# A change to a kernel

A Trainium2 kernel in raw Bass. Each change is traced through the code before it is run; then its result is given, and at the end why.

## The inputs

From the reference program:

~~~python
D_MODEL = 1024
BATCH = 1
SEQ = 256
DEPTH = 2
N_A = DEPTH // 2
N_B = DEPTH - N_A
CONV_W = 3
D_FF = 2816
N_HEADS = 16
N_KV_GROUPS = 4
HPG = N_HEADS // N_KV_GROUPS
HEAD_DIM = 64
CMP_LEN = 32
CMP_STRIDE = 16
CMP_HIDDEN = 128
SLC_LEN = 64
N_SEL = 16
WINDOW = 512
Q_BLOCK = 128
BAND = WINDOW + Q_BLOCK
N_BUCKETS = 32
MAX_DISTANCE = 128
N_KV_SLOTS = 6
EPS = 1e-6
NEG = -1e30
kernel_name = 'yoco_shortconv_nsa_hybrid'
_drawn_inputs = setup_inputs
def setup_inputs(seed: int = 0) -> dict:
    key = jax.random.key(seed)
    k = jax.random.split(key, 20)
    def nrm(kk, shape, scale):
        return jax.random.normal(kk, shape, jnp.float32) * scale
    def gain(kk, shape):
        return 1.0 + 0.02 * jax.random.normal(kk, shape, jnp.float32)
    d, f, hd = D_MODEL, D_FF, N_HEADS * HEAD_DIM
    return {
        'x': nrm(k[0], (BATCH, SEQ, d), 1.0),
        'mix_norm': gain(k[1], (DEPTH, d)),
        'a_w_in': nrm(k[2], (N_A, d, 3 * d), d ** -0.5),
        'a_conv': nrm(k[3], (N_A, CONV_W, d), CONV_W ** -0.5),
        'a_w_out': nrm(k[4], (N_A, d, d), d ** -0.5),
        'ffn_norm': gain(k[5], (DEPTH, d)),
        'ffn_up': nrm(k[6], (DEPTH, d, 2 * f), d ** -0.5),
        'ffn_conv': nrm(k[7], (DEPTH, CONV_W, 2 * f), CONV_W ** -0.5),
        'ffn_down': nrm(k[8], (DEPTH, f, d), f ** -0.5),
        'kv_norm': gain(k[9], (d,)),
        'w_kv': nrm(k[10], (d, N_KV_SLOTS * N_KV_GROUPS * HEAD_DIM), d ** -0.5),
        'cmp_pe': nrm(k[11], (2, CMP_LEN, HEAD_DIM), 0.1),
        'cmp_w1': nrm(k[12], (2, CMP_LEN * HEAD_DIM, CMP_HIDDEN), (CMP_LEN * HEAD_DIM) ** -0.5),
        'cmp_b1': nrm(k[13], (2, CMP_HIDDEN), 0.02),
        'cmp_w2': nrm(k[14], (2, CMP_HIDDEN, HEAD_DIM), CMP_HIDDEN ** -0.5),
        'b_w_qg': nrm(k[15], (N_B, d, hd + 3 * N_HEADS), d ** -0.5),
        'b_w_o': nrm(k[16], (N_B, hd, d), hd ** -0.5),
        'rel_bias': nrm(k[17], (N_BUCKETS, N_HEADS), 0.5),
        'final_norm': gain(k[18], (d,)),
    }
def setup_inputs(seed=0):
    import zlib
    import numpy as np
    out = dict(_drawn_inputs(seed))
    spreads = {}
    factors = {'ffn_norm': 3.358, 'kv_norm': 8.0, 'cmp_pe': 11.04, 'cmp_b1': 47.85, 'final_norm': 8.418}
    for name, (base, spread) in spreads.items():
        noise = np.random.default_rng([zlib.crc32(name.encode()), seed]).standard_normal(out[name].shape)
        drawn = base * np.exp(spread * noise) if base else spread * noise
        out[name] = jnp.asarray(drawn.astype(out[name].dtype))
    for name, factor in factors.items():
        out[name] = (out[name] * factor).astype(out[name].dtype)
    return out
~~~

## The kernel

This version passes the check below. Parts that the changes do not touch are left out, as marked.

~~~python
import math
from contextlib import ExitStack
import numpy as np
import concourse.bass as bass
from concourse import mybir
ALU = mybir.AluOpType
ACT = mybir.ActivationFunctionType
F32 = mybir.dt.float32
F32R = mybir.dt.float32r
P = 128
D = 1024
T = 256
KT = D // P
F = 2816
FU = F // P
AU = D // P
HEADS = 16
GROUPS = 4
HPG = HEADS // GROUPS
HD = 64
CL, CS = 32, 16
NC = (T - CL) // CS + 1
BUCKETS = 32
MAXD = 128
EPS = 1e-6
NEG = -1e30
PW = 1024
PAR = {}
_at = 0
for _name, _n in (("gains", 6 * KT), ("a_taps", 3 * AU), ("f_taps", 2 * 2 * FU * 3), ("pe", 2 * 16),
                  ("b1", 2), ("w2", 2 * HD)):
    PAR[_name] = _at
    _at += _n
NPAR = _at
GAIN = {"mix0": 0, "ffn0": 1, "kv": 2, "mix1": 3, "ffn1": 4, "final": 5}
B_ORDER = ([("cmp", t) for t in range(4)] + [("key", t) for t in range(4)] + [("val", t) for t in range(4)]
           + [("w1", 0), ("gate", 0), ("w1", 1), ("q", 0), ("w1", 2), ("q", 1), ("w1", 3)] + [("q", t) for t in range(2, 8)]
           + [("o", t) for t in range(8)])
NB = len(B_ORDER)
UP_SLOTS, DOWN_SLOTS = 6, 3
AHEAD = 6
O_FIRST = B_ORDER.index(("o", 0))
Q_BEFORE = 5
Q_ROUND = {1: 5, 4: 6, 7: 7}
def q_index(t):
    return B_ORDER.index(("q", t))
NC0 = (P - CL) // CS + 1
def plan_pieces():
    order = [("a", "up", u, c) for u in range(AU) for c in range(3)]
    order += [("f0", "up", u, c) for u in range(FU) for c in range(2)]
    order += [("b", "up", b, 0) for b in range(NB)]
    order += [("f1", "up", u, c) for u in range(FU) for c in range(2)]
    downs = [("a", "down", u, 0) for u in range(AU)] + [("f0", "down", u, 0) for u in range(FU)]
    downs += [("f1", "down", u, 0) for u in range(FU)]
    table = {}
    for keys in (order, downs):
        used, turns = {}, {}
        for n, key in enumerate(keys):
            st, kind, u, c = key
            if kind == "up":
                slot = {"a": 3 * (u % 2) + c, "b": (u + 2) % 6}.get(st, 2 * (u % 3) + c)
            else:
                slot = UP_SLOTS + (u % 2 if st == "a" else u % 3)
            turns[slot] = turns.get(slot, 0) + 1
            table[key] = dict(n=n, slot=slot, turn=turns[slot], prev=used.get(slot))
            used[slot] = n
    return table
def bucket_of(dist):
    half = BUCKETS // 2
    if dist < half:
        return dist
    large = half + int(np.float32(np.log(np.float32(dist) / np.float32(half))) / np.float32(math.log(MAXD / half))
                       * np.float32(BUCKETS - half))
    return min(large, BUCKETS - 1)
def one_hot_of_distances():
    hot = np.zeros((BUCKETS + 1, 512), np.float32)
    for m in range(511):
        hot[bucket_of(255 - m) if m <= 255 else BUCKETS, m] = 1.0
    return hot
def build(nc, xT, par, hot, rel, a_up, a_down, f_up, f_down, b_up, b_down, scratch, out):
    piece = plan_pieces()
    ctx = ExitStack()
    with ctx:
        def sb(name, shape, dt=F32):
            return ctx.enter_context(nc.sbuf_tensor(name, shape, dt))
        def sem(name):
            return ctx.enter_context(nc.semaphore(name))
# ... lines 88 to 91 left out
        gq_lo = sb("gq_lo", [P, KT, T], F32R)
        w_hi = sb("w_hi", [P, UP_SLOTS + DOWN_SLOTS, PW], F32R)
        w_lo = sb("w_lo", [P, UP_SLOTS + DOWN_SLOTS, PW], F32R)
        staged = sb("staged", [P, UP_SLOTS + 1, PW])
        bias = sb("bias", [P, HEADS, T])
        y = sb("y", [P, 2, 16 * 4 * NC], F32R)
# ... lines 98 to 103 left out
        eps = sb("eps", [P, 1])
        small = sb("small", [P, 320])
        work = sb("work", [P, 8560])
        def part(at, n, rows=P):
            return work[0:rows, at:at + n]
# ... lines 109 to 120 left out
        NS = 800
# ... lines 122 to 134 left out
        tiny = sb("tiny", [P, 1])
        bank = [ctx.enter_context(nc.psum_tensor(f"bank{i}", [P, 512], F32)) for i in range(8)]
# ... lines 137 to 163 left out
        NORM = {"a": 0, "f0": 1, "b": 2, "f1": 3, "end": 4}
        GAIN_OF = {"a": "mix0", "f0": "ffn0", "b": "kv", "f1": "ffn1"}
        LAST_PIECE = {"f0": (used_down, piece[("a", "down", AU - 1, 0)]["n"]), "b": (used_down, piece[("f0", "down", FU - 1, 0)]["n"]),
                      "f1": (used_up, piece[("b", "up", NB - 1, 0)]["n"]), "end": (used_down, piece[("f1", "down", FU - 1, 0)]["n"])}
        RSTD_AT = {"a": 2, "f0": 3, "b": 5, "f1": 6, "end": 7}
        def looped(i):
            return not isinstance(i, int)
        ROUNDS = 6
        def gain(name, kt):
            at = PAR["gains"] + GAIN[name] * KT + kt
            return params[:, at:at + 1]
        def tap(st, c, i, k, ring, which):
            if st == "a":
                at = PAR["a_taps"] + 3 * k + which + 3 * ring * i
            else:
                at = PAR["f_taps"] + 3 * ((int(st[1]) * 2 + c) * FU + k) + which + 3 * ring * i
            return params[:, bass.ds(at, 1)]
        def piece_of(st, kind, k, c):
            return piece[(st, kind, k, c)]
        def before(q, st, kind):
            if st[0] == "f" and kind == "down":
                return max(-1 if q["prev"] is None else q["prev"], q["n"] - DOWN_SLOTS)
            return q["prev"]
        def stride(st, kind):
            return {"a": {"up": 6, "down": 2}}.get(st, {"up": 6, "down": 3})[kind]
        blocks = [y[:], gx[:, :, 0:16 * 4 * NC]]
        hidden = [bank[6], bank[3]]
        def pair_bank(b):
            return bank[b // 2 % 3][:, b % 2 * T:(b % 2 + 1) * T]
        def q_bank(t):
            return bank[{0: 1, 1: 0, 2: 2}.get(t, 7)][:, 0:T]
        block = ctx.enter_context(nc.Block())
        @block.sync
        def _(sp):
            def load(st, kind, k, c, i=0):
                q = piece_of(st, kind, k, c)
                move = stride(st, kind) * i
                ring = 2 if st == "a" else 3
                s = min(q["slot"], UP_SLOTS)
                if kind == "up":
                    if q["prev"] is not None:
                        sp.wait_ge(lo_up, q["prev"] + 1 + move)
                elif q["n"] > 0:
                    sp.wait_ge(lo_down, q["n"] + move)
                unit = k + ring * i
                if st == "a":
                    src = a_up[unit, c] if kind == "up" else a_down[unit]
                elif st == "b":
                    src = b_up[k] if k < O_FIRST else b_down[k - O_FIRST]
                else:
                    src = f_up[int(st[1]), unit, c] if kind == "up" else f_down[int(st[1]), unit]
                n = 8 * 3 * HEADS if st == "b" and B_ORDER[k][0] == "gate" else PW
                sp.dma_start(staged[:, s, 0:n], src[:, 0:n]).then_inc(landed[s], 16)
            def ups(st, k, i=0):
                for c in range(3 if st == "a" else 2):
                    load(st, "up", k, c, i)
            ups("a", 0)
            ups("a", 1)
            load("a", "down", 0, 0)
            with sp.Fori(0, AU // 2 - 1) as i:
                for k in (2, 3):
                    ups("a", k, i)
                    load("a", "down", k - 1, 0, i)
            load("a", "down", AU - 1, 0)
            for st in ("f0", "f1"):
                ups(st, 0)
                load(st, "down", 0, 0)
                ups(st, 1)
                ups(st, 2)
                with sp.Fori(0, ROUNDS) as i:
                    for k in (3, 4, 5):
                        ups(st, k, i)
                        load(st, "down", k - 2, 0, i)
                ups(st, FU - 1)
                for k in range(FU - 3, FU):
                    load(st, "down", k, 0)
                if st == "f0":
                    for b in range(NB):
                        load("b", "up", b, 0)
            for b in range(4):
                sp.wait_ge(out_done, 2 * b + 2)
                sp.dma_start(out[:, 2 * b:2 * b + 2, :], x[:, 2 * b:2 * b + 2, :]).then_inc(stored, 16)
            sp.wait_ge(stored, 64)
        @block.gpsimd
        def _(pool):
            nc.gpsimd.memset(ones[:], 1.0).then_inc(consts_done, 1)
            nc.gpsimd.memset(ident[:], 0.0).then_inc(consts_done, 1)
            nc.gpsimd.memset(eps[:], EPS).then_inc(consts_done, 1)
            nc.gpsimd.memset(rowmask[:], 1.0).then_inc(consts_done, 1)
            pool.wait_ge(consts_done, 4)
            nc.gpsimd.affine_select(out=ident[:], in_=ident[:], compare_op=ALU.not_equal, fill=1.0, base=0,
                                    pattern=[[-1, P]], channel_multiplier=1).then_inc(consts_done, 1)
            nc.gpsimd.affine_select(out=rowmask[:], in_=rowmask[:], compare_op=ALU.is_ge, fill=0.0, base=P - CL,
                                    pattern=[[0, 1]], channel_multiplier=-1).then_inc(consts_done, 1)
            def norm(st):
                k = NORM[st]
                for b in range(1, 3):
                    pool.wait_ge(squared, 4 * k + b + 1)
                    if b > 1:
                        pool.wait_ge(summed, 2 * k + 1)
                    total = sumsq[:].rearrange("p h t -> p (h t)")
                    nc.gpsimd.tensor_tensor(total, total, squares[:, b % 2, :], ALU.add).then_inc(summed, 1)
            def pads(n):
                nc.gpsimd.memset(shifted[:, :, :, 0:2], 0.0).then_inc(padded, 1)
            pads(0)
            norm("a")
            pool.wait_ge(rows_copied, 1)
            pool.dma_start(scratch, rows_sb).then_inc(rows_stored, 16)
            pool.wait_ge(rows_stored, 16)
            diagonals = bass.AP(tensor=scratch.tensor, offset=0, ap=[[1, P], [384, HEADS], [1, T]])
            pool.dma_start(bias[:], diagonals).then_inc(bias_landed, 16)
            norm("f0")
            norm("b")
            for j in range(2):
                pool.wait_ge(tokens_shifted, j + 1)
                if j:
                    pool.wait_ge(block_lo_done, 1)
                tok, pe_j = tokens[:, j, 0, 0:1], params[:, PAR["pe"] + 16 * j:PAR["pe"] + 16 * j + 16]
                tok = bass.AP(tensor=tok.tensor, offset=tok.offset, ap=[tok.ap[0], [2, 16], [T, GROUPS], [CS, NC]])
                pe_j = pe_j.unsqueeze(2).unsqueeze(3).to_broadcast([P, 16, GROUPS, NC])
                nc.gpsimd.tensor_tensor(block_in.rearrange("p (i g c) -> p i g c", i=16, g=GROUPS), tok, pe_j,
                                        ALU.add).then_inc(block_done, 1)
                pool.wait_ge(block_hi_done, j + 1)
                nc.gpsimd.tensor_tensor(blocks[j][:, 1, :], block_in, blocks[j][:, 0, :].bitcast(F32),
                                        ALU.subtract).then_inc(block_lo_done, 1)
            pool.wait_ge(block_lo_done, 2)
            nc.gpsimd.memset(soft[:, :, NC0:NC], 0.0).then_inc(zeroed, 1)
            for e in range(HEADS):
                pool.wait_ge(weighted, e + 1)
                for n in NARROW:
                    at, w = SPANS[n]
                    q = nc.gpsimd.tensor_scalar(soft[:, e % 3, at:at + w], soft[:, e % 3, at:at + w],
                                                stats[:, e % 3, 18 + n:19 + n], None, ALU.mult)
                q.then_inc(normed, 1)
            pool.wait_ge(headed, HEADS)
            pads(1)
            norm("f1")
            norm("end")
        @block.scalar
        def _(act):
# ... lines 304 to 306 left out
            for b in range(4):
                act.dma_start(x[:, 2 * b:2 * b + 2, :], xT[:, 2 * b:2 * b + 2, :]).then_inc(x_landed[b], 16)
            def lead(st, kind, k, c, i=0):
                q = piece_of(st, kind, k, c)
                move = stride(st, kind) * i
                s = min(q["slot"], UP_SLOTS)
                hi, used = (hi_up, used_up) if kind == "up" else (hi_down, used_down)
                if kind == "up":
                    act.wait_ge(landed[s], 16 * q["turn"] + 16 * i)
                else:
                    act.wait_ge(landed[s], 16 * (q["n"] + 1) + 16 * move)
                last = before(q, st, kind)
                if last is not None and last >= 0:
                    act.wait_ge(used, last + 1 + move)
                n = 8 * 3 * HEADS if st == "b" and B_ORDER[k][0] == "gate" else PW
                nc.scalar.activation(w_hi[:, q["slot"], 0:n], staged[:, s, 0:n], ACT.Copy).then_inc(hi, 1)
            def norm(st, first=False, meanwhile=()):
                k = NORM[st]
                for b in range(4):
                    if first:
                        act.wait_ge(x_landed[b], 16)
                    else:
                        act.wait_ge(x_new, 4 * (k - 1) + b + 1)
                    if first and b == 0:
                        act.wait_ge(par_landed, 16)
                    if st != "end":
                        for kt in (2 * b, 2 * b + 1):
                            nc.scalar.activation(gx_hi[:, kt, :], x[:, kt, :], ACT.Copy,
                                                 scale=gain(GAIN_OF[st], kt)).then_inc(gx_hi_done, 1)
                    if b == 3:
                        act.wait_ge(summed, 2 * k + 1)
                    dst = sumsq[:].rearrange("p h t -> p (h t)") if b == 0 else squares[:, b % 2, :]
                    nc.scalar.activation(dst, x[:, 2 * b:2 * b + 2, :].rearrange("p k t -> p (k t)"),
                                         ACT.Square).then_inc(squared, 1)
                nc.scalar.activation(tiny[:, 0:1], eps[:], ACT.Sqrt)
                for q in meanwhile:
                    lead(*q)
                act.wait_ge(norm_summed, k + 1)
                q = nc.scalar.activation(deviation, bank[3][:, 0:T], ACT.Sqrt, bias=eps[:], scale=1.0 / D)
                if st == "b":
                    q = nc.scalar.activation(rstd_t[:, 2:4], bank[3][:, T:T + 2], ACT.Sqrt, bias=eps[:], scale=1.0 / D)
                q.then_inc(deviated, 1)
            def step(st, k, ahead, i=0):
                ring = 2 if st == "a" else 3
                r = k % ring
                u = k + ring * i
                early, middle, late = ahead
                for q in early:
                    lead(*q)
                for c in range(1 if st == "a" else 2):
                    if c == 0:
                        act.wait_ge(scaled[st], u + 1)
                    nc.scalar.activation(conv[:, r, c, :], shifted[:, r, c, 2:2 + T], ACT.Copy,
                                         scale=tap(st, c, i, k, ring, 2)).then_inc(tapped[st], 1)
                for q in middle:
                    lead(*q)
                if st != "a":
                    act.wait_ge(convolved[st], 4 * u + 3)
                    nc.scalar.activation(conv[:, r, 0, :], conv[:, r, 0, :], ACT.Silu).then_inc(silued[st], 1)
                act.wait_ge(y_done[st], u + 1)
                q = piece_of(st, "down", k, 0)
                back = {"a": 2, "f0": 3, "f1": 3}[st]
                if k >= back or looped(i):
                    act.wait_ge(used_down, q["n"] - back + 1 + stride(st, "down") * i)
                nc.scalar.activation(y_hi[:, r * T:(r + 1) * T], conv[:, r, 1, :], ACT.Copy).then_inc(y_hi_done[st], 1)
                for q in late:
                    lead(*q)
            def stage(st, nxt):
                if st == "a":
                    step(st, 0, AHEAD_A(0))
                    step(st, 1, AHEAD_A(1))
                    with act.Fori(0, 2) as i:
                        for k in (2, 3):
                            step(st, k, AHEAD_A(k, i), i)
                else:
                    step(st, 0, ([(st, "down", 1, 0)], [], []))
                    with act.Fori(0, ROUNDS) as i:
                        for k in (1, 2, 3):
                            step(st, k, AHEAD_F(st, k, i), i)
                    step(st, 19, AHEAD_F(st, 19))
                units = AU if st == "a" else FU
                step(st, units - 2, (nxt[0][0:1], nxt[0][1:2], [(st, "down", units - 1, 0)]))
                step(st, units - 1, ([], [], nxt[1]))
            lead("a", "up", 0, 0)
            norm("a", first=True, meanwhile=START_A)
            stage("a", [UPS("f0", 0), UPS("f0", 1)])
            norm("f0", meanwhile=UPS("f0", 2))
            lead("f0", "down", 0, 0)
            stage("f0", [B_PIECES(0, 2), B_PIECES(2, 4)])
            norm("b", meanwhile=B_PIECES(4, 6))
            for kt in range(KT):
                nc.scalar.activation(gq_hi[:, kt, :], x[:, kt, :], ACT.Copy, scale=gain("mix1", kt)).then_inc(gq_hi_done, 1)
            UB = piece[("b", "up", 0, 0)]["n"]
            for b, (what, t) in enumerate(B_ORDER):
                if b in (2, 4):
                    j = b // 2 - 1
                    act.wait_ge(b_evacuated, 2 * j + 2)
                    nc.scalar.activation(tokens[HD:P, j, :, 0:T - 1], tokens[0:HD, j, :, 1:T], ACT.Copy).then_inc(tokens_shifted, 1)
                if b in (6, 12):
                    j = 0 if b == 6 else 1
                    act.wait_ge(block_done, j + 1)
# ... lines 408 to 418 left out
                if (what, t) == ("q", 2):
                    act.wait_ge(gelu_step, 3)
                    nc.scalar.activation(gelu[:, 3, :], gelu[:, 2, :], ACT.Tanh, scale=math.sqrt(2 / math.pi)).then_inc(gelu_tanh, 1)
                lead("b", "up", b + AHEAD, 0)
                if (what, t) == ("q", Q_BEFORE - 1):
                    break
            for e in range(HEADS + 4):
# ... lines 426 to 436 left out
                                                 bias=stats[:, e % 3, 6 + n:7 + n], accum_out=stats[:, e % 3, 12 + n:13 + n])
                    q.then_inc(exped, 1)
                if 2 <= e < HEADS + 2:
                    h = e - 2
                    act.wait_ge(turned0, h + 1)
                    if h >= 2:
                        act.wait_ge(headed, h - 1)
                    nc.scalar.activation(probsT[:, h % 2, 0:512], bank[4][:], ACT.Copy).then_inc(probs0, 1)
                if e in Q_ROUND:
                    lead("b", "up", q_index(Q_ROUND[e]) + AHEAD, 0)
            for q in WHILE_O:
                lead(*q)
            norm("f1", meanwhile=UPS("f1", 2))
            lead("f1", "down", 0, 0)
            stage("f1", [[], []])
            norm("end")
        @block.vector
        def _(dve):
            def rest(st, kind, k, c, i=0):
                q = piece_of(st, kind, k, c)
                move = stride(st, kind) * i
                s = min(q["slot"], UP_SLOTS)
                hi, lo = (hi_up, lo_up) if kind == "up" else (hi_down, lo_down)
                dve.wait_ge(hi, q["n"] + 1 + move)
                n = 8 * 3 * HEADS if st == "b" and B_ORDER[k][0] == "gate" else PW
                nc.vector.tensor_tensor(w_lo[:, q["slot"], 0:n], staged[:, s, 0:n], w_hi[:, q["slot"], 0:n].bitcast(F32),
                                        ALU.subtract).then_inc(lo, 1)
            def norm(st, first=False, meanwhile=()):
                k = NORM[st]
                def residual(b):
                    if b < 3:
                        dve.wait_ge(acc_done, 3 * (k - 1) + b + 1)
                    else:
                        done, n = LAST_PIECE[st]
                        dve.wait_ge(done, n + 1)
                    xb = x[:, 2 * b:2 * b + 2, :].rearrange("p k t -> p (k t)")
                    nc.vector.tensor_tensor(xb, xb, bank[4 + b][:], ALU.add).then_inc(x_new, 1)
                if not first:
                    residual(0)
                    residual(1)
                for b in range(4):
                    if st != "end":
                        for kt in (2 * b, 2 * b + 1):
                            dve.wait_ge(gx_hi_done, 8 * k + kt + 1)
                            if first:
                                dve.wait_ge(par_landed, 16)
                                dve.wait_ge(x_landed[b], 16)
                            nc.vector.scalar_tensor_tensor(gx_lo[:, kt, :], x[:, kt, :], gain(GAIN_OF[st], kt),
                                                           gx_hi[:, kt, :].bitcast(F32), ALU.mult, ALU.subtract).then_inc(gx_lo_done, 1)
                    if not first and b < 2:
                        residual(b + 2)
                for q in meanwhile:
                    rest(*q)
                dve.wait_ge(deviated, k + 1)
                nc.vector.reciprocal(rstd[:], deviation).then_inc(rstd_done, 1)
                if st == "a":
                    dve.wait_ge(rstd_done, 1)
                    nc.vector.tensor_tensor(rstd2, rstd[:], rstd[:], ALU.mult).then_inc(rstd_done, 1)
                elif st == "b":
                    nc.vector.reciprocal(rstd_t[:, 0:2], rstd_t[:, 2:4]).then_inc(rstd_done, 1)
                dve.wait_ge(rstd_done, RSTD_AT[st])
            def step(st, k, ahead, i=0):
                ring = 2 if st == "a" else 3
                r = k % ring
                u = k + ring * i
                early, middle, late = ahead
                last = piece_of(st, "up", k, 2 if st == "a" else 1)
                dve.wait_ge(used_up, last["n"] + 1 + stride(st, "up") * i)
                if st == "a":
                    nc.vector.tensor_tensor(shifted[:, r, 1, 2:2 + T], bank[2 * r][:, 0:T], rstd[:], ALU.mult)
                    nc.vector.tensor_tensor(conv[:, r, 1, :], bank[2 * r][:, T:2 * T], rstd2, ALU.mult).then_inc(convolved[st], 1)
                    dve.wait_ge(convolved[st], 3 * u + 1)
                    nc.vector.tensor_tensor(shifted[:, r, 0, 2:2 + T], bank[2 * r + 1][:, 0:T], conv[:, r, 1, :],
                                            ALU.mult).then_inc(scaled[st], 1)
                    halves, per, off = 1, 3, 1
                else:
                    nc.vector.tensor_tensor(shifted[:, r, :, 2:2 + T], bank[r][:].rearrange("p (c t) -> p c t", c=2),
                                            rstd[:].unsqueeze(1).to_broadcast([P, 2, T]), ALU.mult).then_inc(scaled[st], 1)
                    halves, per, off = 2, 4, 0
                for q in early:
                    rest(*q)
                for c in range(halves):
                    dve.wait_ge(tapped[st], halves * u + c + 1)
                    nc.vector.scalar_tensor_tensor(conv[:, r, c, :], shifted[:, r, c, 1:1 + T], tap(st, c, i, k, ring, 1),
                                                   conv[:, r, c, :], ALU.mult, ALU.add).then_inc(convolved[st], 1)
                for c in range(halves):
                    dve.wait_ge(convolved[st], per * u + off + c + 1)
                    nc.vector.scalar_tensor_tensor(conv[:, r, c, :], shifted[:, r, c, 0:T], tap(st, c, i, k, ring, 0),
                                                   conv[:, r, c, :], ALU.mult, ALU.add).then_inc(convolved[st], 1)
                for q in middle:
                    rest(*q)
                dve.wait_ge(convolved[st], per * u + per)
                if st == "a":
                    nc.vector.tensor_tensor(conv[:, r, 1, :], conv[:, r, 0, :], shifted[:, r, 1, 2:2 + T],
                                            ALU.mult).then_inc(y_done[st], 1)
                else:
                    dve.wait_ge(silued[st], u + 1)
                    nc.vector.tensor_tensor(conv[:, r, 1, :], conv[:, r, 0, :], conv[:, r, 1, :],
                                            ALU.mult).then_inc(y_done[st], 1)
                dve.wait_ge(y_hi_done[st], u + 1)
                nc.vector.tensor_tensor(y_lo[:, r * T:(r + 1) * T], conv[:, r, 1, :], y_hi[:, r * T:(r + 1) * T].bitcast(F32),
                                        ALU.subtract).then_inc(y_lo_done[st], 1)
                for q in late:
                    rest(*q)
            def stage(st, nxt):
                if st == "a":
                    step(st, 0, AHEAD_A(0))
                    step(st, 1, AHEAD_A(1))
                    with dve.Fori(0, 2) as i:
                        for k in (2, 3):
                            step(st, k, AHEAD_A(k, i), i)
                else:
                    step(st, 0, ([(st, "down", 1, 0)], [], []))
                    with dve.Fori(0, ROUNDS) as i:
                        for k in (1, 2, 3):
                            step(st, k, AHEAD_F(st, k, i), i)
                    step(st, 19, AHEAD_F(st, 19))
                units = AU if st == "a" else FU
                step(st, units - 2, (nxt[0][0:1], nxt[0][1:2], [(st, "down", units - 1, 0)]))
                step(st, units - 1, ([], [], nxt[1]))
            nc.vector.memset(table_sb[BUCKETS:BUCKETS + 1, :], NEG).then_inc(table_done, 1)
            dve.wait_ge(rows_done, 1)
            nc.vector.tensor_copy(rows_sb, bank[4][0:HEADS, 0:384]).then_inc(rows_copied, 1)
            rest("a", "up", 0, 0)
            norm("a", first=True, meanwhile=START_A)
            dve.wait_ge(padded, 1)
            stage("a", [UPS("f0", 0), UPS("f0", 1)])
            norm("f0", meanwhile=UPS("f0", 2))
            rest("f0", "down", 0, 0)
            stage("f0", [B_PIECES(0, 2), B_PIECES(2, 4)])
            norm("b", meanwhile=B_PIECES(4, 6))
            UB = piece[("b", "up", 0, 0)]["n"]
            def query(t):
                dve.wait_ge(used_up, UB + q_index(t) + 1)
                nc.vector.scalar_tensor_tensor(backwards(qT[:, t, :]), q_bank(t).rearrange("p (k t) -> p k t", k=2), HD ** -0.5,
                                               rstd[:].rearrange("p (k t) -> p k t", k=2), ALU.mult, ALU.mult).then_inc(b_evacuated, 1)
            for b, (what, t) in enumerate(B_ORDER):
                if what in ("cmp", "key"):
                    dve.wait_ge(used_up, UB + b // 2 * 2 + 2)
                    src = pair_bank(b)
                if what == "cmp":
                    j, a = t // 2, t % 2
# ... lines 579 to 581 left out
                    q.then_inc(b_evacuated, 1)
                elif what == "key":
                    nc.vector.tensor_tensor(keysT[:, t % 2, t // 2, :], src, rstd[:], ALU.mult).then_inc(b_evacuated, 1)
                if what == "key":
# ... lines 586 to 602 left out
                if (what, t) == ("w1", 2):
# ... lines 604 to 610 left out
                    first = gate[:, 0, 0:3 * HEADS:3]
                    nc.vector.tensor_scalar(first, first, rowmask[:], None, ALU.mult).then_inc(gate_done, 1)
                z, a1, a2, th, hid = (gelu[:, n, :] for n in range(5))
                if (what, t) == ("w1", 3):
# ... lines 615 to 638 left out
            for e in range(HEADS + 4):
# ... lines 640 to 656 left out
                if e - 1 in Q_ROUND:
                    query(Q_ROUND[e - 1])
                    rest("b", "up", q_index(Q_ROUND[e - 1]) + AHEAD, 0)
                if e >= 5 and e % 2 == 1:
                    i = (e - 5) // 2
# ... lines 662 to 677 left out
                        q = nc.vector.tensor_scalar(soft[:, r, at:at + w], soft[:, r, at:at + w], stats[:, r, 18 + n:19 + n],
                                                    None, ALU.mult)
                    q.then_inc(normed_far, 1)
                if 2 <= e < HEADS + 2:
                    g = e - 2
                    dve.wait_ge(turned1, g + 1)
                    if g >= 2:
                        dve.wait_ge(headed, g - 1)
                    nc.vector.tensor_copy(probsT[:, g % 2, 512:768], bank[5][:, 0:T])
                    nc.vector.tensor_copy(probsT[0:NC, g % 2, 768:1024], bank[5][0:NC, T:2 * T]).then_inc(probs1, 1)
            for q in WHILE_O:
                rest(*q)
            norm("f1", meanwhile=UPS("f1", 2))
            rest("f1", "down", 0, 0)
            dve.wait_ge(padded, 2)
            stage("f1", [[], []])
            norm("end")
            for kt in range(KT):
                nc.vector.scalar_tensor_tensor(x[:, kt, :], x[:, kt, :], gain("final", kt), rstd[:], ALU.mult,
                                               ALU.mult).then_inc(out_done, 1)
        @block.tensor
        def _(pe):
            def three(out_ap, whi, wlo, xhi, xlo, start, stop):
                nc.tensor.matmul(out_ap, whi, xhi, start=start, stop=False, skip_group_check=True)
                nc.tensor.matmul(out_ap, whi, xlo, start=False, stop=False, skip_group_check=True)
                return nc.tensor.matmul(out_ap, wlo, xhi, start=False, stop=stop, skip_group_check=True)
            def product(q, dst, xh, xl, first, move=0, fresh=None, hi_sem=None):
                s = q["slot"]
                pe.wait_ge(lo_up, q["n"] + 1 + move)
                for kt in range(KT):
                    if fresh is not None:
                        pe.wait_ge(fresh, hi_sem + kt + 1)
                    mm = three(dst, w_hi[:, s, kt * P:kt * P + P], w_lo[:, s, kt * P:kt * P + P],
                               xh[:, kt, :], xl[:, kt, :], first and kt == 0, kt == KT - 1)
                mm.then_inc(used_up, 1)
            def up_place(st, k, c):
                if st == "a":
                    b, half = 2 * (k % 2) + c // 2, c % 2
                else:
                    b, half = k % 3, c
                return bank[b][:, half * T:(half + 1) * T], half == 0
            def up(st, k, i=0):
                fresh = (gx_lo_done, 8 * NORM[st]) if k == 0 else (None, None)
                ring = 2 if st == "a" else 3
                if k >= ring:
                    pe.wait_ge(scaled[st], k - ring + 1 + ring * i)
                move = stride(st, "up") * i
                for c in range(3 if st == "a" else 2):
                    dst, first = up_place(st, k, c)
                    product(piece_of(st, "up", k, c), dst, gx_hi, gx_lo, first, move, *fresh)
            def together(st, todo):
                for q, dst, first in todo:
                    pe.wait_ge(lo_up, q["n"] + 1)
                for kt in range(KT):
                    pe.wait_ge(gx_lo_done, 8 * NORM[st] + kt + 1)
                    if kt == KT - 1:
                        norm(st)
                    for q, dst, first in todo:
                        s = q["slot"]
                        mm = three(dst, w_hi[:, s, kt * P:kt * P + P], w_lo[:, s, kt * P:kt * P + P], gx_hi[:, kt, :],
                                   gx_lo[:, kt, :], first and kt == 0, kt == KT - 1)
                        if kt == KT - 1:
                            mm.then_inc(used_up, 1)
            def share(first, last, s, yh, yl):
                for m in range(KT):
                    mm = three(bank[4 + m // 2][:, (m % 2) * T:(m % 2 + 1) * T], w_hi[:, s, m * P:m * P + P],
                               w_lo[:, s, m * P:m * P + P], yh, yl, first and m % 2 == 0, last)
                    if last and m in (1, 3, 5):
                        mm.then_inc(acc_done, 1)
                return mm
            def down(st, k, i=0):
                ring = 2 if st == "a" else 3
                r = k % ring
                q = piece_of(st, "down", k, 0)
                pe.wait_ge(y_lo_done[st], k + 1 + ring * i)
                pe.wait_ge(lo_down, q["n"] + 1 + stride(st, "down") * i)
                first = not looped(i) and k == 0
                last = not looped(i) and k == (AU if st == "a" else FU) - 1
                share(first, last, q["slot"], y_hi[:, r * T:(r + 1) * T], y_lo[:, r * T:(r + 1) * T]).then_inc(used_down, 1)
            def norm(st):
                k = NORM[st]
                pe.wait_ge(summed, 2 * k + 2)
                pe.wait_ge(squared, 4 * k + 4)
                if k == 0:
                    pe.wait_ge(consts_done, 6)
                parts = [sumsq[:, 0, :], sumsq[:, 1, :], squares[:, 1, 0:T], squares[:, 1, T:2 * T]]
                for h, sq in enumerate(parts):
                    mm = nc.tensor.matmul(bank[3][:, 0:T], ones[:], sq, start=h == 0, stop=h == 3, skip_group_check=True)
                if st == "b":
                    for t in range(2):
                        for h, sq in enumerate(parts):
                            mm = nc.tensor.matmul(bank[3][:, T + t:T + t + 1], sq[:, t * P:t * P + P], ones[:, 0:1],
                                                  start=False, stop=h == 3, skip_group_check=True)
                mm.then_inc(norm_summed, 1)
            def stage(st):
                if st == "a":
                    up(st, 0)
                    norm(st)
                    pe.wait_ge(deviated, 1)
                    up(st, 1)
                    down(st, 0)
                    with pe.Fori(0, AU // 2 - 1) as i:
                        for k in (2, 3):
                            up(st, k, i)
                            down(st, k - 1, i)
                    down(st, AU - 1)
                else:
                    together(st, [(piece_of(st, "up", k, c), *up_place(st, k, c)) for k in range(2) for c in range(2)])
                    up(st, 2)
                    down(st, 0)
                    with pe.Fori(0, ROUNDS) as i:
                        for k in (3, 4, 5):
                            up(st, k, i)
                            down(st, k - 2, i)
                    up(st, FU - 1)
                    for k in range(FU - 3, FU):
                        down(st, k)
            pe.wait_ge(hot_landed, 32)
            pe.wait_ge(table_done, 1)
            nc.tensor.matmul(bank[4][0:HEADS, 0:384], table_sb, hot_sb[:, 0:384], start=True, stop=True).then_inc(rows_done, 1)
            stage("a")
            stage("f0")
            UB = piece[("b", "up", 0, 0)]["n"]
            def queries(t):
                if t == 3:
                    pe.wait_ge(gate_done, 1)
                elif t > 3:
                    pe.wait_ge(b_evacuated, 8 + t)
                product(piece_of("b", "up", q_index(t), 0), q_bank(t), gq_hi, gq_lo, True)
            def compressed():
                pe.wait_ge(hidden_done, 1)
                hid = gelu[:, 4, :]
                w2 = params[:, PAR["w2"]:PAR["w2"] + 2 * HD]
                nc.tensor.matmul(bank[6][0:HD, 128:188], w2[:, 0:HD], hid[:, 0:60], start=True, stop=True)
                for g in range(GROUPS):
                    mm = nc.tensor.matmul(bank[6][0:NC, 256 + HD * g:256 + HD * g + HD], hid[:, 60 + NC * g:60 + NC * g + NC],
                                          w2[:, HD:2 * HD], start=True, stop=True)
                mm.then_inc(cmp_mm, 1)
# ... lines 816 to 925 left out
            for i in range(8):
                q = piece_of("b", "up", O_FIRST + i, 0)
                pe.wait_ge(lo_up, q["n"] + 1)
                share(i == 0, i == 7, q["slot"], gx_hi[:, i, :], gx_lo[:, i, :]).then_inc(used_up, 1)
            stage("f1")
            norm("end")
SPANS = [(0, NC0), (16, NC), (32, P), (32 + P, T), (32 + P + T, P), (32 + 2 * P + T, T)]
NARROW, WIDE = (0, 1, 2, 4), (3, 5)
def head_of(e):
    i, p = e // 2, e % 2
    return (2 * (i // HPG) + p) * HPG + i % HPG
def backwards(ap):
    return ap.rearrange("p (k t) -> p k t", k=2)[:, :, ::-1]
def UPS(st, k, i=0):
    return [(st, "up", k, c, i) for c in range(3 if st == "a" else 2)]
def B_PIECES(a, b):
    return [("b", "up", k, 0) for k in range(a, b)]
def AHEAD_A(k, i=0):
    up = UPS("a", k + 2, i)
    return up[:1], up[1:], [("a", "down", k + 1, 0, i)]
def AHEAD_F(st, k, i=0):
    up = UPS(st, k + 2, i)
    return up[:1], up[1:], [(st, "down", k + 1, 0, i)]
START_A = UPS("a", 0)[1:] + UPS("a", 1) + [("a", "down", 0, 0)]
WHILE_O = B_PIECES(NB - 2, NB) + UPS("f1", 0) + UPS("f1", 1)
def kernel(x, mix_norm, a_w_in, a_conv, a_w_out, ffn_norm, ffn_up, ffn_conv, ffn_down, kv_norm, w_kv, cmp_pe,
           cmp_w1, cmp_b1, cmp_w2, b_w_qg, b_w_o, rel_bias, final_norm):
    import concourse.bacc as bacc
    from concourse.bass_utils import run_bass_kernel_spmd as run
    c = lambda a: np.ascontiguousarray(np.asarray(a))
    tiles = lambda w, n: c(np.asarray(w).reshape(KT, P, n, P).transpose(2, 1, 0, 3)).reshape(n, P, PW)
    feat = lambda v: np.asarray(v).reshape(-1, P).T
    hd = HEADS * HD
    gains = np.concatenate([feat(v) for v in (mix_norm[0], ffn_norm[0], kv_norm, mix_norm[1], ffn_norm[1], final_norm)], 1)
    a_taps = np.asarray(a_conv)[0].reshape(3, AU, P).transpose(2, 1, 0).reshape(P, -1)
    f_taps = np.asarray(ffn_conv).reshape(2, 3, 2 * FU, P).transpose(3, 0, 2, 1).reshape(P, -1)
    pe = np.asarray(cmp_pe).reshape(2, 16, P).transpose(2, 0, 1).reshape(P, -1)
    w2 = np.asarray(cmp_w2).transpose(1, 0, 2).reshape(P, -1)
    par = np.concatenate([gains, a_taps, f_taps, pe, np.asarray(cmp_b1).T, w2], 1)
    a_up = tiles(np.asarray(a_w_in)[0], 3 * AU).reshape(3, AU, P, PW).transpose(1, 0, 2, 3)
    f_up = np.stack([tiles(w, 2 * FU).reshape(2, FU, P, PW).transpose(1, 0, 2, 3) for w in np.asarray(ffn_up)])
    kv = np.asarray(w_kv).reshape(D, 6, GROUPS * HD)
    kv_tiles = lambda s: list(tiles(kv[:, s], 2))
    val = np.concatenate([kv[:, 3], kv[:, 5]], 1).reshape(4, 2, P, 512).transpose(0, 2, 1, 3).reshape(4, P, PW)
    w1 = np.asarray(cmp_w1).reshape(2, 2, 8, P, P).transpose(0, 1, 3, 2, 4).reshape(4, P, PW)
    qg = np.asarray(b_w_qg)[0]
    heads = [head_of(e) for e in range(HEADS)]
    q = tiles(qg[:, :hd].reshape(D, HEADS, HD)[:, heads].reshape(D, hd), 8)
    g = np.zeros((P, PW), qg.dtype)
    g[:, :8 * 3 * HEADS] = qg[:, hd:].reshape(KT, P, 3 * HEADS).transpose(1, 0, 2).reshape(P, -1)
    sets = {"cmp": kv_tiles(0) + kv_tiles(1), "key": kv_tiles(2) + kv_tiles(4), "val": list(val), "w1": list(w1),
            "gate": [g], "q": list(q)}
    b_up = np.stack([sets[what][t] for what, t in B_ORDER[:O_FIRST]])
    b_down = np.asarray(b_w_o)[0].reshape(HEADS, HD, D)[heads].reshape(8, P, PW)
    arrays = {
        "xT": np.asarray(x)[0].T.reshape(KT, P, T).transpose(1, 0, 2), "par": par, "hot": one_hot_of_distances(),
        "rel": rel_bias, "a_up": a_up, "a_down": np.asarray(a_w_out)[0].reshape(AU, P, PW), "f_up": f_up,
        "f_down": np.asarray(ffn_down).reshape(2, FU, P, PW), "b_up": b_up, "b_down": b_down,
    }
    arrays = {k: c(v) for k, v in arrays.items()}
    nc = bacc.Bacc("TRN2", target_bir_lowering=False, num_devices=1)
    args = [nc.dram_tensor(f"in_{k}", v.shape, F32, kind="ExternalInput").ap() for k, v in arrays.items()]
    scratch = nc.dram_tensor("bias_rows", [HEADS, 384], F32, kind="Internal").ap()
    out = nc.dram_tensor("out", (P, KT, T), F32, kind="ExternalOutput").ap()
    build(nc, *args, scratch, out)
    r = run(nc, [{f"in_{k}": v for k, v in arrays.items()}], core_ids=[0])
    return c(r.results[0]["out"].transpose(2, 1, 0)).reshape(1, T, D)
~~~

## The check

Each version is built for the chip and then run in the instruction-level simulator with its race detector on. The run must end, and the outputs must be finite and agree with the reference within bounds. A version can fail by a data race, a semaphore race, a deadlock, NaN or inf, wrong values, a read of memory that it has not written, or a refusal by the build. The simulator fills memory that was never written with NaN and refuses most reads of bytes that still belong to an earlier tile.

## Change 1, to the kernel above

~~~diff
--- before.py
+++ after.py
@@ -60,7 +60,7 @@
             if kind == "up":
                 slot = {"a": 3 * (u % 2) + c, "b": (u + 2) % 6}.get(st, 2 * (u % 3) + c)
             else:
-                slot = UP_SLOTS + (u % 2 if st == "a" else u % 3)
+                slot = UP_SLOTS + (u % 3 if st != "a" else 2 if u == AU - 1 else u % 2)
             turns[slot] = turns.get(slot, 0) + 1
             table[key] = dict(n=n, slot=slot, turn=turns[slot], prev=used.get(slot))
             used[slot] = n
@@ -217,29 +217,38 @@
             def ups(st, k, i=0):
                 for c in range(3 if st == "a" else 2):
                     load(st, "up", k, c, i)
+            def b_pieces(first, last):
+                for b in range(first, last):
+                    load("b", "up", b, 0)
             ups("a", 0)
             ups("a", 1)
-            load("a", "down", 0, 0)
             with sp.Fori(0, AU // 2 - 1) as i:
                 for k in (2, 3):
                     ups("a", k, i)
-                    load("a", "down", k - 1, 0, i)
+                    load("a", "down", k - 2, 0, i)
+            ups("f0", 0)
+            load("a", "down", AU - 2, 0)
+            ups("f0", 1)
             load("a", "down", AU - 1, 0)
             for st in ("f0", "f1"):
-                ups(st, 0)
                 load(st, "down", 0, 0)
-                ups(st, 1)
                 ups(st, 2)
+                load(st, "down", 1, 0)
                 with sp.Fori(0, ROUNDS) as i:
                     for k in (3, 4, 5):
                         ups(st, k, i)
-                        load(st, "down", k - 2, 0, i)
+                        load(st, "down", k - 1, 0, i)
                 ups(st, FU - 1)
-                for k in range(FU - 3, FU):
-                    load(st, "down", k, 0)
                 if st == "f0":
-                    for b in range(NB):
-                        load("b", "up", b, 0)
+                    b_pieces(0, 4)
+                load(st, "down", FU - 2, 0)
+                if st == "f0":
+                    b_pieces(4, 6)
+                load(st, "down", FU - 1, 0)
+                if st == "f0":
+                    b_pieces(6, NB)
+                    ups("f1", 0)
+                    ups("f1", 1)
             for b in range(4):
                 sp.wait_ge(out_done, 2 * b + 2)
                 sp.dma_start(out[:, 2 * b:2 * b + 2, :], x[:, 2 * b:2 * b + 2, :]).then_inc(stored, 16)
@@ -346,6 +355,8 @@
                 if st == "b":
                     q = nc.scalar.activation(rstd_t[:, 2:4], bank[3][:, T:T + 2], ACT.Sqrt, bias=eps[:], scale=1.0 / D)
                 q.then_inc(deviated, 1)
+                if st[0] == "f":
+                    nc.scalar.activation(tiny[:, 0:1], eps[:], ACT.Silu)
             def step(st, k, ahead, i=0):
                 ring = 2 if st == "a" else 3
                 r = k % ring
@@ -378,21 +389,22 @@
                     with act.Fori(0, 2) as i:
                         for k in (2, 3):
                             step(st, k, AHEAD_A(k, i), i)
+                    step(st, AU - 2, (nxt[0:1], nxt[1:2], [("a", "down", AU - 2, 0), ("a", "down", AU - 1, 0)] + nxt[2:3]))
+                    step(st, AU - 1, ([], nxt[3:], []))
                 else:
-                    step(st, 0, ([(st, "down", 1, 0)], [], []))
+                    step(st, 0, NOTHING)
                     with act.Fori(0, ROUNDS) as i:
                         for k in (1, 2, 3):
                             step(st, k, AHEAD_F(st, k, i), i)
-                    step(st, 19, AHEAD_F(st, 19))
-                units = AU if st == "a" else FU
-                step(st, units - 2, (nxt[0][0:1], nxt[0][1:2], [(st, "down", units - 1, 0)]))
-                step(st, units - 1, ([], [], nxt[1]))
+                    early, middle, late = AHEAD_F(st, FU - 3)
+                    step(st, FU - 3, (early, middle, late + nxt[0:1]))
+                    step(st, FU - 2, (nxt[1:2], nxt[2:3], [(st, "down", FU - 1, 0)] + nxt[3:]))
+                    step(st, FU - 1, NOTHING)
             lead("a", "up", 0, 0)
             norm("a", first=True, meanwhile=START_A)
-            stage("a", [UPS("f0", 0), UPS("f0", 1)])
-            norm("f0", meanwhile=UPS("f0", 2))
-            lead("f0", "down", 0, 0)
-            stage("f0", [B_PIECES(0, 2), B_PIECES(2, 4)])
+            stage("a", UPS("f0", 0) + UPS("f0", 1))
+            norm("f0", meanwhile=SOON("f0"))
+            stage("f0", B_PIECES(0, 4))
             norm("b", meanwhile=B_PIECES(4, 6))
             for kt in range(KT):
                 nc.scalar.activation(gq_hi[:, kt, :], x[:, kt, :], ACT.Copy, scale=gain("mix1", kt)).then_inc(gq_hi_done, 1)
@@ -446,9 +458,8 @@
                     lead("b", "up", q_index(Q_ROUND[e]) + AHEAD, 0)
             for q in WHILE_O:
                 lead(*q)
-            norm("f1", meanwhile=UPS("f1", 2))
-            lead("f1", "down", 0, 0)
-            stage("f1", [[], []])
+            norm("f1", meanwhile=SOON("f1"))
+            stage("f1", [])
             norm("end")
         @block.vector
         def _(dve):
@@ -545,25 +556,26 @@
                     with dve.Fori(0, 2) as i:
                         for k in (2, 3):
                             step(st, k, AHEAD_A(k, i), i)
+                    step(st, AU - 2, (nxt[0:1], nxt[1:2], [("a", "down", AU - 2, 0), ("a", "down", AU - 1, 0)] + nxt[2:3]))
+                    step(st, AU - 1, ([], nxt[3:], []))
                 else:
-                    step(st, 0, ([(st, "down", 1, 0)], [], []))
+                    step(st, 0, NOTHING)
                     with dve.Fori(0, ROUNDS) as i:
                         for k in (1, 2, 3):
                             step(st, k, AHEAD_F(st, k, i), i)
-                    step(st, 19, AHEAD_F(st, 19))
-                units = AU if st == "a" else FU
-                step(st, units - 2, (nxt[0][0:1], nxt[0][1:2], [(st, "down", units - 1, 0)]))
-                step(st, units - 1, ([], [], nxt[1]))
+                    early, middle, late = AHEAD_F(st, FU - 3)
+                    step(st, FU - 3, (early, middle, late + nxt[0:1]))
+                    step(st, FU - 2, (nxt[1:2], nxt[2:3], [(st, "down", FU - 1, 0)] + nxt[3:]))
+                    step(st, FU - 1, NOTHING)
             nc.vector.memset(table_sb[BUCKETS:BUCKETS + 1, :], NEG).then_inc(table_done, 1)
             dve.wait_ge(rows_done, 1)
             nc.vector.tensor_copy(rows_sb, bank[4][0:HEADS, 0:384]).then_inc(rows_copied, 1)
             rest("a", "up", 0, 0)
             norm("a", first=True, meanwhile=START_A)
             dve.wait_ge(padded, 1)
-            stage("a", [UPS("f0", 0), UPS("f0", 1)])
-            norm("f0", meanwhile=UPS("f0", 2))
-            rest("f0", "down", 0, 0)
-            stage("f0", [B_PIECES(0, 2), B_PIECES(2, 4)])
+            stage("a", UPS("f0", 0) + UPS("f0", 1))
+            norm("f0", meanwhile=SOON("f0"))
+            stage("f0", B_PIECES(0, 4))
             norm("b", meanwhile=B_PIECES(4, 6))
             UB = piece[("b", "up", 0, 0)]["n"]
             def query(t):
@@ -687,10 +699,9 @@
                     nc.vector.tensor_copy(probsT[0:NC, g % 2, 768:1024], bank[5][0:NC, T:2 * T]).then_inc(probs1, 1)
             for q in WHILE_O:
                 rest(*q)
-            norm("f1", meanwhile=UPS("f1", 2))
-            rest("f1", "down", 0, 0)
+            norm("f1", meanwhile=SOON("f1"))
             dve.wait_ge(padded, 2)
-            stage("f1", [[], []])
+            stage("f1", [])
             norm("end")
             for kt in range(KT):
                 nc.vector.scalar_tensor_tensor(x[:, kt, :], x[:, kt, :], gain("final", kt), rstd[:], ALU.mult,
@@ -775,11 +786,14 @@
                     norm(st)
                     pe.wait_ge(deviated, 1)
                     up(st, 1)
-                    down(st, 0)
-                    with pe.Fori(0, AU // 2 - 1) as i:
+                    for k in (2, 3):
+                        up(st, k)
+                        down(st, k - 2)
+                    with pe.Fori(1, AU // 2 - 1) as i:
                         for k in (2, 3):
                             up(st, k, i)
-                            down(st, k - 1, i)
+                            down(st, k - 2, i)
+                    down(st, AU - 2)
                     down(st, AU - 1)
                 else:
                     together(st, [(piece_of(st, "up", k, c), *up_place(st, k, c)) for k in range(2) for c in range(2)])
@@ -942,11 +956,14 @@
     return [("b", "up", k, 0) for k in range(a, b)]
 def AHEAD_A(k, i=0):
     up = UPS("a", k + 2, i)
-    return up[:1], up[1:], [("a", "down", k + 1, 0, i)]
+    return up[:1], up[1:], [("a", "down", k, 0, i)]
 def AHEAD_F(st, k, i=0):
     up = UPS(st, k + 2, i)
     return up[:1], up[1:], [(st, "down", k + 1, 0, i)]
-START_A = UPS("a", 0)[1:] + UPS("a", 1) + [("a", "down", 0, 0)]
+def SOON(st):
+    return [(st, "down", 0, 0)] + UPS(st, 2) + [(st, "down", 1, 0)]
+NOTHING = ([], [], [])
+START_A = UPS("a", 0)[1:] + UPS("a", 1)
 WHILE_O = B_PIECES(NB - 2, NB) + UPS("f1", 0) + UPS("f1", 1)
 def kernel(x, mix_norm, a_w_in, a_conv, a_w_out, ffn_norm, ffn_up, ffn_conv, ffn_down, kv_norm, w_kv, cmp_pe,
            cmp_w1, cmp_b1, cmp_w2, b_w_qg, b_w_o, rel_bias, final_norm):
~~~

### Trace

1. The hunks, in order.
- `plan_pieces`: stage a's down unit 7 moves from slot 7 to slot 8.
- `sync`: the load order changes. Stage a's loop loads `k - 2` instead of `k - 1`, and the separate `load("a", "down", 0, 0)` goes. f and b pieces are interleaved differently, and f1's first four up pieces move earlier. Touches `staged`, `landed`, `lo_up`, `lo_down`.
- Scalar `norm`: a throwaway Silu into `tiny`.
- Scalar and vector `stage` and calls: new placement of `lead`/`rest`, using `SOON`, `NOTHING` and a flat `nxt`.
- Tensor `stage("a")`: `down` lags `up` by two units. The first trip is peeled and the loop starts at 1.
- Helpers: `AHEAD_A` issues down `k`, and `START_A` loses down 0.

2. Slots. Stage a's downs 0..6 take slots 6,7,6,7,6,7,6, and down 7 takes 8. f0 down 0 (n=8, slot 6) has prev 6, so `before` gives max(6, 5)=6. Down 1 (n=9, slot 7) has prev 5, giving max(5, 6)=6. Down 2 (n=10, slot 8) has prev 7, giving 7. In the lead, down 7 of stage a has `prev` None, so it does not wait. Slot 8 has had no earlier user, so this closes. `staged` is separate: `s = min(q["slot"], UP_SLOTS)` sends every down piece to `staged[:, 6]` and `landed[6]`.

3. Tensor stage a. The order becomes up 0, norm, up 1, up 2, down 0, up 3, down 1, then for i=1,2 up 4, down 2, up 5, down 3, up 6, down 4, up 7, down 5, and last downs 6 and 7. The peeled part passes integers, so `first = not looped(i) and k == 0` is true for the real down 0. In the loop k-2=0 has a looped i, so `first` is False, and the waits are `y_lo_done` 1+2i and `lo_down` 1+2i, that is 3 and 5. Those are right for units 2 and 4. Up 2 waits `scaled` >= 1 and up 3 waits 2, which the vector engine reaches in steps 0 and 1. No cycle here.

4. Scalar and vector order in stage a. Step 0 handles up 2 and down 0, step 1 up 3 and down 1. The loop steps handle up 4 to 7 and downs 2 to 5, step 6 handles f0 up 0, downs 6 and 7, and f0 up 1 c=0, and step 7 takes f0 up 1 c=1. Down 2 has prev 0, so its lead waits `used_down` >= 1 + 2i. For i=0 that is down 0, which the tensor engine runs after up 2; both its operands come from step 0. `y_hi` for unit 2 waits `used_down` >= 1, also met. This ordering closes.

5. Sync, stage a, by hand. The wait is chosen while the program is built: `elif q["n"] > 0: sp.wait_ge(lo_down, q["n"] + move)`. In the loop the down keys are now 0 and 1, with n=0 and n=1.
- i=0, k=2: up unit 2 waits `lo_up` 1, 2, 3. Down unit 0 needs no wait, since it is the first use of `staged[6]`.
- i=0, k=3: up unit 3 waits 4, 5, 6. Down unit 1 has n=1 and waits `lo_down` >= 1.
- i=1, k=2: up unit 4 waits `lo_up` 7, 8, 9. Down unit 2 uses key 0, so n=0 and the branch emits no wait at all; `move` = 2 is never used for one.
- i=1, k=3: unit 3 waits `lo_down` >= 1 + 2 = 3.
- i=2: unit 4 is again without a wait, and unit 5 waits 5.
After the loop, unit 6 has n=6 and waits 6, and unit 7 waits 7.

6. Does another wait protect `staged[6]` before unit 2's DMA? Unit 1 must have been read by both `lead` (scalar copy into `w_hi`) and `rest` (vector subtraction), which `lo_down` >= 2 would prove. The sync engine has only seen `lo_down` >= 1 and `lo_up` >= 9. `lo_up` = 9 comes from `rest` of up unit 2 c=2, in `middle` of vector step 0. `lo_down` = 1 comes from that step's `late`, so it is the later of the two. Unit 1's `rest` is in `late` of step 1, a full step afterwards. The `lo_up` waits therefore do not cover it.

7. Follow the schedule. When step 0 ends, `lo_down` = 1 releases sync, which issues unit 1's DMA into `staged[:, 6, 0:1024]`. The waits for `lo_up` 7, 8, 9 are already met, so three up DMAs follow, and then unit 2's DMA goes to the same `staged[:, 6, 0:1024]`. Unit 1's transfer may still be in flight, and its readers in step 1 wait on the up piece, taps and `y_hi_done` first. Could queue order keep the two writes apart? The Trainium skill's DMA page says data descriptors from one issuing queue carry no barrier and that only a completion wait orders dependent DMAs. It gives no help here. Even if unit 1 landed first, unit 2's write has no order against the scalar `nc.scalar.activation(w_hi..., staged...)` and the vector `staged` read of unit 1. This is a data race, write against write and write against read.

8. The same overlap also touches `landed[6]`. The scalar engine waits for 16*(1+1)=32 for unit 1 while unit 2's increments may be arriving. The Trainium skill's DMA page warns that two DMAs in flight on one semaphore can fill the count early. That is a semaphore fault from the same missing wait. The overwriting of `staged[6]` is the direct one, and the repeat at i=2 (unit 4 over unit 3, `lo_down` >= 4 missing) is alike.

9. f stages. f0 down 0 has n=8 and f1 down 0 has n=30, so both emit a wait. Sync issues downs 0 and 1, then the loop issues key 2,3,4 with `move` 3i, units 2..19, then 20 and 21. Scalar and vector issue `SOON` (downs 0, 1), `AHEAD_F` downs 2..20, then 21. The counts agree. At the tail, b pieces 0..3 need `lo_up` of f0 up units 19 and 20, reached by step 18, and down 20 needs `lo_down` 28, also from step 18. b pieces 4 and 5 need up unit 21 from step 19, and down 21 needs 29 from step 19. No cycle appears. f1's up pieces after `b_pieces(6, NB)` keep piece order.

10. The Silu writes `tiny[:, 0:1]` from `eps`, on the engine that already writes it with Sqrt. Nothing printed reads `tiny`. It changes no value. Lines 304 to 306 and the declarations are left out, but none could supply sync's missing wait inside the printed loop.

11. Weighing. The tensor loop was peeled so that key 0 is special only on the first trip, while sync's loop was not, so its key 0 loses the `lo_down` wait at i=1 and i=2. The overwrite of `staged[6]` is unordered on every schedule and arrives early, in stage a. The `landed[6]` ambiguity is its companion and ranks second. The forecast is a data race on `staged` between successive stage-a down loads and the readers of the earlier one.

Verdict before the run: it fails with a data race (chance of passing: 4 in 100).

### Result

The version failed with a data race.

~~~text
RaceCondition: Single-core race (core 0)
WRITE(staged) without proper synchronization with prior op WRITE(staged) that updates landed6 to 32, but this WRITE only waited on landed6 >= 16. Both are SDMA packets (numbered per (queue, engine) ring, over the whole run, in the order their producers registered them): prior is packets on HWDGE queue of SP (qSPDynamicHW) engines 0,1,2,3,4,5,6,7,8,9,10,11,12,13,14,15 (#13 on engine 0); current is packets on HWDGE queue of SP (qSPDynamicHW) engines 0,1,2,3,4,5,6,7,8,9,10,11,12,13,14,15 (#17 on engine 0): same ring (engine 0), but no packet from #13 up to (not including) #17 carries DMB or WB, a [cut]
Prior Instruction I-131 :  SP DMACopy out=[dt.float32@staged_set+6144:[[7168, 128], [1, 1024]], R64[SP_bcreg0_lo:SP_bcreg0_hi]] in=[dt.float32@in_a_down_set:R[SP_tmp_129][[1024, 128], [1, 1024]], R64[SP_bcreg0_lo:SP_bcreg0_hi]] queue=qSPDynamicHW mode=Copy oob_is_err=True cce_op=AluOpType.bypass single_packet=False ant_dge_precooked=True  update:S[landed6]+=16
Current Instruction I-97 :  SP DMACopy out=[dt.float32@staged_set+6144:[[7168, 128], [1, 1024]], R64[SP_bcreg0_lo:SP_bcreg0_hi]] in=[dt.float32@in_a_down_set:R[SP_tmp_95][[1024, 128], [1, 1024]], R64[SP_bcreg0_lo:SP_bcreg0_hi]] queue=qSPDynamicHW mode=Copy oob_is_err=True cce_op=AluOpType.bypass single_packet=False ant_dge_precooked=True  update:S[landed6]+=16
~~~

## Trying a fix

Steps 5 to 7 found this fault. I-131 is stage a's down unit 1, raising landed6 to 32; I-97 is unit 2, ordered only after landed6 >= 16, both writing slot 6 of `staged`. Looped key 0 needs its `lo_down` wait. The message is cut.

~~~diff
--- before.py
+++ after.py
@@ -204,5 +204,5 @@
                     if q["prev"] is not None:
                         sp.wait_ge(lo_up, q["prev"] + 1 + move)
-                elif q["n"] > 0:
+                elif q["n"] > 0 or looped(i):
                     sp.wait_ge(lo_down, q["n"] + move)
                 unit = k + ring * i
~~~

Looped key 0 now waits for `lo_down` >= 0, 2 and 4, so units 2 and 4 follow the last read of units 1 and 3, and `landed[6]` has one load in flight. Each awaited `rest` needs only loads issued earlier, so no cycle appears. The first wait, for 0, holds at once. What remains is a fault hidden behind this one, in the moved tails or in left-out lines; the printed orders and counts agree. Chance of passing: 87 in 100.

The patched version passed the check.

The run confirms the cause: with looped key 0 waiting, the race is gone and no second fault shows, so the forecast's hidden fault did not appear. The patch cures it, though it was not run on a chip. Its first-trip wait for 0 orders nothing. The waits for 2 and 4 are the ones that one shared staging slot needs, so no safe overlap and no part of the change is given up.

## Why change 1 failed

The rule is that a load into a reused slot waits until the slot's last content has been read, and a wait left out at build time is left out of every trip. It comes from `elif q["n"] > 0:`, a Python test on the key. Before the change the loop used keys 1 and 2, and key 0 was loaded outside it, where skipping is right.

A chip can be harmed: without that wait nothing orders unit 2's write after unit 1's write, or after the scalar and vector reads of unit 1.

The trace in hindsight. The forecast of a data race was right. Step 5 decided it, with step 6 showing that `lo_up` does not cover the gap. Step 7 holds too.

Step 1 overstates one hunk: in the issue order only f1's up unit 1 moves, ahead of f1's down 0, while up unit 0 already followed the last b piece.

The companion in step 8, early counts on `landed[6]`, goes with the same missing wait, which the patched version restores. Steps 3, 4 and 9, on cycles and later counts, are supported by its pass. Step 10 named left-out lines only to say that none could supply sync's missing wait, which holds: sync's `load` and its loop are printed whole.

To carry over. When a change moves a call into a hardware loop under a key whose wait is skipped at build time for the first use, check that the skipped wait is still emitted for the later trips.
